# A change to a kernel

A Trainium2 kernel in Tile. Each change is traced through the code before it is run; then its result is given, and at the end why.

## The inputs

From the reference program:

~~~python
D_MODEL = 1024
BATCH = 1
SEQ = 512
DEPTH = 2
GRID_W = 64
CTX_LEN = 256
N_HEADS = 8
N_KV_HEADS = 2
HEAD_DIM = 64
Q_GROUP = N_HEADS // N_KV_HEADS
WINDOW = 128
ATTN_BLOCK = 128
ROPE_THETA = 10000.0
D_SSM = D_MODEL // 2
SSM_GROUP = 16
N_SSM_GROUPS = D_SSM // SSM_GROUP
SSM_STATE = 64
N_EXPERT_GROUPS = 4
EXPERTS_PER_GROUP = 8
N_EXPERTS = N_EXPERT_GROUPS * EXPERTS_PER_GROUP
TOP_K = 2
D_EXPERT = D_MODEL // 2
MOE_BLOCK = 128
Q_W = N_HEADS * HEAD_DIM
KV_W = N_KV_HEADS * HEAD_DIM
D_IN = Q_W + 2 * KV_W + D_SSM + 2 * D_MODEL
EPS = 1e-6
NEG_INF = -1e30
F32 = jnp.float32
kernel_name = 'hybrid_s5_swa_hmoe_prefix'
_drawn_inputs = setup_inputs
def setup_inputs(seed: int = 0) -> dict:
    key = jax.random.key(seed)
    ks = iter(jax.random.split(key, 40))
    nrm = lambda shape: jax.random.normal(next(ks), shape, F32)
    L2 = (DEPTH, 2, N_SSM_GROUPS)
    return {
        'x': nrm((BATCH, SEQ, D_MODEL)),
        'c': nrm((BATCH, D_MODEL)),
        'ctx': nrm((BATCH, CTX_LEN, D_MODEL)),
        'c_ctx': nrm((D_MODEL,)),
        'w_mod': nrm((DEPTH, D_MODEL, 6 * D_MODEL)) * (0.5 * D_MODEL ** -0.5),
        'b_mod': nrm((DEPTH, 6 * D_MODEL)) * 0.01,
        'g_norm1': 1.0 + 0.01 * nrm((DEPTH, D_MODEL)),
        'g_norm2': 1.0 + 0.01 * nrm((DEPTH, D_MODEL)),
        'w_in': nrm((DEPTH, D_MODEL, D_IN)) * D_MODEL ** -0.5,
        'attn_sink': 0.1 * nrm((DEPTH, N_HEADS)),
        'ssm_lam_re': -0.5 + 0.01 * nrm(L2 + (SSM_STATE,)),
        'ssm_lam_im': jnp.pi * jnp.arange(SSM_STATE, dtype=F32) + 0.01 * nrm(L2 + (SSM_STATE,)),
        'ssm_log_dt': jax.random.uniform(next(ks), L2, F32, minval=math.log(1e-3), maxval=math.log(1e-1)),
        'ssm_b_re': nrm(L2 + (SSM_STATE, SSM_GROUP)) * (2 * SSM_GROUP) ** -0.5,
        'ssm_b_im': nrm(L2 + (SSM_STATE, SSM_GROUP)) * (2 * SSM_GROUP) ** -0.5,
        'ssm_c_re': nrm(L2 + (SSM_GROUP, SSM_STATE)) * SSM_STATE ** -0.5,
        'ssm_c_im': nrm(L2 + (SSM_GROUP, SSM_STATE)) * SSM_STATE ** -0.5,
        'ssm_d': nrm((DEPTH, D_SSM)),
        'w_glu': nrm((DEPTH, D_SSM, D_SSM)) * D_SSM ** -0.5,
        'w_br_attn': nrm((DEPTH, Q_W, D_MODEL)) * Q_W ** -0.5,
        'w_br_ssm': nrm((DEPTH, D_SSM, D_MODEL)) * D_SSM ** -0.5,
        'w_out': nrm((DEPTH, D_MODEL, D_MODEL)) * D_MODEL ** -0.5,
        'w_router_group': nrm((DEPTH, D_MODEL, N_EXPERT_GROUPS)) * D_MODEL ** -0.5,
        'w_router_expert': nrm((DEPTH, D_MODEL, N_EXPERTS)) * D_MODEL ** -0.5,
        'w_exp_gate': nrm((DEPTH, N_EXPERTS, D_MODEL, D_EXPERT)) * D_MODEL ** -0.5,
        'w_exp_up': nrm((DEPTH, N_EXPERTS, D_MODEL, D_EXPERT)) * D_MODEL ** -0.5,
        'w_exp_down': nrm((DEPTH, N_EXPERTS, D_EXPERT, D_MODEL)) * D_EXPERT ** -0.5,
        'g_final': 1.0 + 0.01 * nrm((D_MODEL,)),
    }
def setup_inputs(seed=0):
    import zlib
    import numpy as np
    out = dict(_drawn_inputs(seed))
    spreads = {}
    factors = {'b_mod': 3.569,
     'g_norm1': 8.0,
     'g_norm2': 4.457,
     'attn_sink': 8.0,
     'ssm_lam_re': 8.0,
     'ssm_lam_im': 3.062,
     'ssm_log_dt': 3.433,
     'ssm_b_re': 3.676,
     'ssm_b_im': 3.594,
     'ssm_c_re': 3.769,
     'ssm_c_im': 4.125,
     'g_final': 6.238}
    for name, (base, spread) in spreads.items():
        noise = np.random.default_rng([zlib.crc32(name.encode()), seed]).standard_normal(out[name].shape)
        drawn = base * np.exp(spread * noise) if base else spread * noise
        out[name] = __import__('jax').numpy.asarray(drawn.astype(out[name].dtype))
    for name, factor in factors.items():
        out[name] = (out[name] * factor).astype(out[name].dtype)
    return out
~~~

## The kernel

This version passes the check below. Parts that the changes do not touch are left out, as marked.

~~~python
import math
from contextlib import ExitStack
import concourse.bass as bass
import concourse.tile as tile
from concourse import mybir
from concourse.bass import ds
F32 = mybir.dt.float32
F32R = mybir.dt.float32r
BF = mybir.dt.bfloat16
I32 = mybir.dt.int32
AF = mybir.ActivationFunctionType
OP = mybir.AluOpType
AX = mybir.AxisListType
ET = mybir.EngineType
D = 1024
S_LAT = 512
S_CTX = 256
NT = 6
DEPTH = 2
# ... lines 20 to 43 left out
O_U, O_K, O_V, O_Q, O_GS, O_GA = 0, 512, 640, 768, 1280, 2304
# ... lines 45 to 76 left out
def rope_table(np):
# ... lines 78 to 80 left out
    for rc, pos in enumerate((t // 64, t % 64)):
        a = f[:, None] * pos[None, :]
        o[0, :, rc, :] = np.cos(a)
        o[1, :, rc, 0] = -np.sin(a)
        o[1, :, rc, 1] = np.sin(a)
# ... lines 86 to 92 stand in the diff
        for i, f in enumerate(lst):
            items.append(((i + 0.5) / len(lst), n, i, f))
    for _, _, _, f in sorted(items, key=lambda t: t[:3]):
        f()
class K:
    def __init__(self, es, tc, d, dbg=None):
# ... lines 99 to 102 left out
        self.const = ent(tc.tile_pool(name="const", bufs=1))
        self.main = ent(tc.tile_pool(name="main", bufs=1))
        self.temp = ent(tc.tile_pool(name="temp", bufs=N_TEMP))
        self.low = ent(tc.tile_pool(name="low", bufs=N_LOW))
        self.sm = ent(tc.tile_pool(name="sm", bufs=1))
        self.dram = ent(tc.tile_pool(name="scr", bufs=1, space=bass.MemoryType.DRAM))
        self.psum = ent(tc.tile_pool(name="ps", bufs=1, space=bass.MemoryType.PSUM))
    def m4(self, shape, name, dt=F32):
        return self.main.tile(shape, dt, tag="m4", name=name, bufs=N_MAIN)
    def mt(self, shape, name, dt=F32):
        return self.main.tile(shape, dt, tag="mt", name=name, bufs=N_MT)
    def mw(self, shape, name, dt=F32):
        return self.main.tile(shape, dt, tag="mw", name=name, bufs=N_MW)
    def t4(self, shape, name, dt=F32):
        return self.temp.tile(shape, dt, tag="t4", name=name)
# ... lines 118 to 124 stand in the diff
        return self.nc.sync.dma_start(out, in_)
    def st(self, out, in_):
        return self.nc.scalar.dma_start(out, in_)
    def copy(self, out, in_):
# ... lines 129 to 131 left out
        return self.nc.scalar.activation(out, in_, AF.Copy)
    def tap(self, name, ap):
        if name in self.dbg:
            self.nc.sync.dma_start(self.dbg[name], ap)
# ... lines 136 to 149 stand in the diff
        mm(ps, wh, xh, start=start, stop=False)
        mm(ps, wh, xl, start=False, stop=False)
        mm(ps, wl, xh, start=False, stop=stop)
    def setup(self):
        nc, d = self.nc, self.d
        self.cT = self.const.tile([128, 8, 2], F32, name="cT")
        self.dma(self.cT, d["cc"])
        self.c = self.const.tile([128, C_K], F32, name="ctab")
        self.dma(self.c, d["const"][:, :C_K])
        c2 = self.s2k([128, C_N - C_K], "ctab2")
        self.dma(c2, d["const"][:, C_K:])
# ... lines 161 to 170 left out
        cs = self.const.tile([128, 8, 2], F32, name="cs")
# ... lines 172 to 178 left out
    def clear_overflow(self):
        z = self.t4([128, D], "zero")
        self.nc.vector.memset(z, 0.0)
        o = self.ybuf[E_N * CAP:].rearrange("(p a) d -> p a d", p=128)
        self.dma(o, z[:, None, :].to_broadcast([128, NB_MAX * CAP // 128, D]))
    def mod(self, l):
        nc, d = self.nc, self.d
        w = d["w_mod"][l].rearrange("(p k) n -> p k n", k=8)
        md = self.dram.tile([2, 6144], F32, name=f"md{l}")
        rounds = []
        for i in range(3):
            st = {}
# ... lines 191 to 200 left out
                        nc.tensor.matmul(st["ps"][32 * q:32 * q + 32, :512], self.ccT[:, k, :], wt[q // 2][:, q % 2],
                                         start=(k == 0), stop=(k == 7))
            def end(i=i, st=st):
# ... lines 204 to 207 left out
                if i != 1:
                    p0 = 64 if i == 0 else 0
                    gr = self.s2k([128, 512], "grow")
                    for q in range(2):
                        self.dma(gr[p0 + 32 * q:p0 + 32 * q + 32],
                                 dap(d["g_norm1" if i == 0 else "g_norm2"], l * D + q * 512, [[0, 32], [1, 512]]))
                row = self.s2k([128, 512], "modrow")
                nc.vector.tensor_add(row, st["ps"][:, :512], brow)
                if i != 1:
                    nc.vector.scalar_tensor_tensor(row[p0:p0 + 64], row[p0:p0 + 64], 1.0, gr[p0:p0 + 64],
                                                   op0=OP.add, op1=OP.mult)
                for q in range(4):
                    self.st(dap(md, (i * 4 + q) * 512, [[6144, 2], [1, 512]]), row[32 * q:32 * q + 2])
            rounds.append([lambda kk=kk, part=part: part(kk) for kk in range(4)] + [end])
        return rounds, md
    def vrow(self, md, r, v, name, al=None):
# ... lines 224 to 250 stand in the diff
            pv = ps.rearrange("p (k c) -> p k c", k=4)
            if T < 2:
                cs = slice(T * 128, T * 128 + 128)
                parts = [(self.hc[0][hf][:, :, cs], self.hc[1][hf][:, :, cs], pv)]
            else:
                cs = slice((T - 2) * 128, (T - 1) * 128)
                parts = [(self.hl[0][hf * 2 + a][:, :, cs], self.hl[1][hf * 2 + a][:, :, cs], pv[:, 2 * a:2 * a + 2])
                         for a in range(2)]
            for hi, lo, src in parts:
                self.split(src, hi, lo, nc.vector)
    def xl(self, k):
# ... lines 262 to 269 stand in the diff
        if lat:
            pl = self.b1(name + "l")
            for k in range(8):
                self.mm3(pl, (wh[:, k], wl[:, k]), self.xl(k), k == 0, k == 7)
        if ctx:
            pc = self.b1(name + "c")
            for k in range(8):
                self.mm3(pc[:, :256], (wh[:, k], wl[:, k]), self.xc(k), k == 0, k == 7)
        return pl, pc
    def u_tile(self, l, m):
        nc = self.nc
        pl, pc = self.gemm(self.win(l, O_U + m * 128, "wu"), name="pu")
        ut = self.t4([128, 8, 128], "ut")
        nc.vector.tensor_copy(ut[:, :, 32:96], pl.rearrange("p (c s) -> p s c", s=8))
        cv = pc[:, :256].rearrange("p (c s) -> p s c", s=8)
        nc.scalar.activation(ut[:, :, 0:32], cv, AF.Copy)
        nc.scalar.activation(ut[:, :, 96:128], cv, AF.Copy)
        for s in range(8):
            self.st(dap(self.ud, s * 16 * 4096 + m * 8 * 128, [[128, 8], [4096, 16], [1, 128]]), ut[:, s])
    def rope(self, out, ps):
        nc = self.nc
        raw = self.s2k([128, 512], "rraw")
        nc.scalar.activation(raw, ps, AF.Copy)
        sw = self.s2k([128, 512], "rsw")
        nc.vector.stream_shuffle(sw, raw, [(i + 16) % 32 for i in range(32)])
        nc.gpsimd.tensor_mul(sw, sw, self.rt[:, 1])
        nc.vector.tensor_mul(out, ps, self.rt[:, 0])
        nc.vector.tensor_add(out, out, sw)
    def k_tile(self, l):
        pl, pc = self.gemm(self.win(l, O_K, "wk"), name="pk")
        self.kT = self.m4([128, 768], "kT")
        self.copy(self.kT[:, :256], pc[:, :256])
        self.rope(self.kT[:, 256:], pl)
    def v_tile(self, l):
        nc = self.nc
        pl, pc = self.gemm(self.win(l, O_V, "wv"), name="pv")
        vT = self.t4([128, 768], "vT")
        self.copy(vT[:, :256], pc[:, :256])
# ... lines 308 to 314 stand in the diff
    def q_tile(self, l, g, ctx_out):
        if g % 2 == 0:
            self.ql.append(self.m4([128, 2, 512], "qTl"))
        pl, pc = self.gemm(self.win(l, O_Q + g * 128, "wq"), ctx=ctx_out, name="pq")
        if ctx_out:
            self.copy(self.qc[:, g], pc[:, :256])
        self.rope(self.ql[g // 2][:, g % 2], pl)
    def attn_prep(self, l, ctx_out):
        nc = self.nc
        sink = self.sm.tile([128, 8], F32, tag="sink", name="sink")
        self.dma(sink, dap(self.d["attn_sink"], l * 8, [[0, 128], [1, 8]]))
        self.nsink = self.sm.tile([128, 8], F32, tag="nsink", name="nsink")
        nc.vector.tensor_scalar(self.nsink, sink, -1.0, None, op0=OP.mult)
    def attn_alloc(self, ctx_out):
        self.al = [self.m4([128, 2, 512], "al") for _ in range(2)]
        self.ac = self.m4([128, 4, 256], "ac") if ctx_out else None
    def attn_part(self, T, kv):
# ... lines 332 to 337 left out
        if n >= 0:
            def src(g):
                return self.ql[g // 2][:, g % 2, n * 128:n * 128 + 128]
        else:
# ... lines 342 to 348 stand in the diff
        runs = []
        i = 0
        while i < len(keys):
            j = i
            while j + 1 < len(keys) and keys[j + 1] == keys[j] + 1 and (j + 1) % 4 != 0:
                j += 1
            runs.append((i, j))
            i = j + 1
        masks = []
        if n > 0:
            masks.append((keys.index(2 + n - 1), 1))
        if 0 <= n < 3:
            masks.append((keys.index(2 + n + 1), 2))
        P = []
        for hg in range(4):
            hh = kv * 4 + hg
            ps = self.s2("pS")
# ... lines 366 to 371 left out
            for (i, mk) in masks:
                nc.tensor.matmul(ps[:, i * 128:(i + 1) * 128], self.bfc[:, 0], self.bfc[:, mk],
                                 start=False, stop=True, skip_group_check=True)
            nc.vector.tensor_reduce(st[:, 0, hg:hg + 1], ps[:, :ncol], axis=AX.X, op=OP.max, negate=True)
            nc.vector.tensor_scalar(st[:, 1, hg:hg + 1], st[:, 0, hg:hg + 1], 0.125, self.nsink[:, hh:hh + 1],
                                    op0=OP.mult, op1=OP.min)
            p = self.t4([128, 640], "P")
            nc.scalar.activation(p[:, :ncol], ps[:, :ncol], AF.Exp, scale=0.125,
                                 bias=st[:, 1, hg:hg + 1], accum_out=st[:, 2, hg:hg + 1])
            P.append(p)
        nc.vector.tensor_sub(st[:, 3], st[:, 1], self.nsink[:, kv * 4:kv * 4 + 4])
        nc.scalar.activation(st[:, 4], st[:, 3], AF.Exp)
        nc.vector.tensor_add(st[:, 3], st[:, 4], st[:, 2])
        nc.vector.reciprocal(st[:, 3], st[:, 3])
# ... lines 386 to 392 stand in the diff
            self.copy(PT, pt)
            nc.tensor.matmul(po[lo:lo + 64], self.v[:, kt, lo:lo + 64], PT, start=(i == 0), stop=(i == len(keys) - 1))
        if kv == 1:
            pv = po.rearrange("p (g q) -> p g q", g=4)
            if n >= 0:
                for a in range(2):
                    cs = slice(n * 128, n * 128 + 128)
                    self.copy(self.al[a][:, :, cs], pv[:, 2 * a:2 * a + 2])
            else:
                cs = slice(T * 128, T * 128 + 128)
                self.copy(self.ac[:, :, cs], pv)
    def ssm_prep(self, l):
        nc, d = self.nc, self.d
        V = nc.vector
        sm = self.sm
# ... lines 408 to 433 left out
        rt = t32("srt")
# ... lines 435 to 447 left out
        sh, s1, nr, ai, den = t32("ssh"), t32("ss1"), t32("snr"), t32("sai"), t32("sden")
# ... lines 449 to 504 left out
        kd = self.dram.tile([32, 16, 240], F32, name=f"kd{l}")
# ... lines 506 to 524 left out
    def ssm_W(self, s, b, E):
        W = self.mt([128, 2, 4, 8, 16], "sW")
        self.outer(s, W, b * 4, 0, 1, False, E)
        s["W"][b] = W
    def ssm_mats(self, l, s, b):
        nc = self.nc
        V, G = nc.vector, nc.gpsimd
        g0 = b * 4
# ... lines 533 to 539 left out
        G.tensor_mul(a, s["tau"][:, g0:g0 + 4, None].to_broadcast([128, 4, 128]),
# ... lines 541 to 544 left out
        V.scalar_tensor_tensor(a, a, -1.0, a, op0=OP.mult, op1=OP.max)
        nc.scalar.activation(rot[:, 0], a, AF.Sin, scale=-TWO_PI, bias=self.cst[:, 1:2])
        G.tensor_mul(UD[:, 1], s["rho"][:, g0:g0 + 4, None].to_broadcast([128, 4, 128]),
                     self.c[:, None, C_M01:C_M01 + 128].to_broadcast([128, 4, 128]))
        CA = self.mt([128, 2, 4, 8, 16], "sCA")
        self.outer(s, CA, g0, 8, 0, True, V)
        s["mats"][b] = dict(CA=CA, rot=rot, U=UD[:, 0], D0=UD[:, 1], Kf=Kf)
    def ssm_win(self, s, b):
        nc = self.nc
# ... lines 554 to 560 stand in the diff
        s["mats"][b]["Win"] = Win
    def ssm_kern(self, l, s, c):
        nc = self.nc
# ... lines 564 to 570 stand in the diff
                W = s["W"][2 * c + gq]
                for q in range(4):
                    g = g0 + gq * 4 + q
                    for ri in range(2):
                        o = (ri * 32 + g) * 16
                        n = min(32, 1024 - o)
                        nc.tensor.matmul(pk[dr][32 * q:32 * q + n, gq * 128:gq * 128 + 128],
# ... lines 578 to 580 left out
        Kt = self.s2k([128, 2, 15, 16], "Kt")
        kf = pk[0][:, :256].rearrange("p (a s m) -> p a s m", a=2, s=8)
        kr = pk[1][:, :256].rearrange("p (a s m) -> p a s m", a=2, s=8)
        V.tensor_copy(Kt[:, :, 0:7], kf[:, :, 0:7])
        nc.scalar.activation(Kt[:, :, 8:15], kr[:, :, 1:8], AF.Copy)
        tk = self.sm.tile([128, 2, 16], F32, tag="tk", name="tk")
        V.tensor_mul(tk, self.c[:, None, C_ID16:C_ID16 + 16].to_broadcast([128, 2, 16]),
                     s["dd"][:, c * 2:c * 2 + 2, None].to_broadcast([128, 2, 16]))
        V.tensor_add(tk, tk, kf[:, :, 7])
        V.tensor_add(Kt[:, :, 7], tk, kr[:, :, 0])
        kd = s["kd"]
# ... lines 592 to 603 stand in the diff
        self.st(dap(s["kf"], g0 * 128, [[4096, 128], [1, 1024]]), Kf.rearrange("p g c -> p (g c)"))
    def ssm_pre(self, l):
        s = {}
        out = [lambda: s.update(self.ssm_prep(l))]
        for c in range(4):
# ... lines 609 to 614 stand in the diff
        V, G = nc.vector, nc.gpsimd
        ncol = 96 if ctx_out else 64
        m = s["mats"][b]
        U = m["U"]
        pv = self.s2("pV")
# ... lines 620 to 624 left out
        def rt(ri):
            return m["rot"][:, ri].rearrange("p g c -> p (g c)")
        T1 = self.t4([128, 2, 512], "T1")
        T2 = self.t4([128, 2, 512], "T2")
# ... lines 629 to 642 left out
        G.memset(zv[64:128, :, :, 127:128], 0.0)
# ... lines 644 to 646 left out
        X1 = self.t4([128, 2, 4, ncol], "X1")
        X2 = self.t4([128, 2, 4, ncol], "X2")
# ... lines 649 to 652 left out
        m["X"] = X1
    def ssm_out(self, l, s, b, ctx_out):
        nc = self.nc
        ncol = 96 if ctx_out else 64
# ... lines 657 to 663 stand in the diff
            nc.tensor.matmul(o, CA[:, 0, g].rearrange("p s m -> p (s m)"), X[:, 0, g], start=False, stop=False)
            nc.tensor.matmul(o, CA[:, 1, g].rearrange("p s m -> p (s m)"), X[:, 1, g], start=False, stop=True)
        Y = self.s2k([128, 4, ncol], "sY")
        nc.scalar.activation(Y, py[:, :4 * ncol].rearrange("p (g c) -> p g c", g=4), AF.Gelu_apprx_tanh)
        yd = s["yd"]
        self.st(dap(yd, b * 4 * 96, [[32 * 96, 128], [96, 4], [1, ncol]]), Y)
        del s["mats"][b]
    def z_split(self, s, ctx_out):
        nc = self.nc
        ncol = 96 if ctx_out else 64
        s["zl"] = [[self.mt([128, 2, 512], "zl" + "hl"[i], F32R) for _ in range(2)] for i in range(2)]
        if ctx_out:
            s["zc"] = [self.mt([128, 4, 256], "zc" + "hl"[i], F32R) for i in range(2)]
        for k in range(4):
            z = self.t4([128, 8, 96], "z")
            for t in range(8):
                self.dma(z[:, t, :ncol], dap(s["yd"], t * 16 * 3072 + k * 8 * 96, [[96, 8], [3072, 16], [1, ncol]]))
            parts = [(z[:, :, 0:64], s["zl"][0][k // 2][:, k % 2], s["zl"][1][k // 2][:, k % 2])]
            if ctx_out:
                parts.append((z[:, :, 64:96], s["zc"][0][:, k], s["zc"][1][:, k]))
            for src, hi, lo in parts:
                self.split(src.rearrange("p t c -> p c t"), hi.rearrange("p (c t) -> p c t", t=8),
                           lo.rearrange("p (c t) -> p c t", t=8))
    def glu_tile(self, l, s, m, ctx_out):
        nc = self.nc
        if m == 0:
# ... lines 690 to 697 stand in the diff
            todo.append((256, lambda k: (s["zc"][0][:, k], s["zc"][1][:, k]), self.src[:, m]))
        for n, x, dst in todo:
            ps = self.b1("pglu")
            for k in range(4):
                self.mm3(ps[:, :n], (wh[:, k], wl[:, k]), x(k), k == 0, k == 3)
            sg = self.s2k([128, 512], "sg")
            nc.scalar.activation(sg[:, :n], ps[:, :n], AF.Sigmoid)
            zh, zl = x(m)
            nc.gpsimd.tensor_add(dst, zh.bitcast(F32), zl.bitcast(F32))
            nc.vector.tensor_mul(dst, dst, sg[:, :n])
    def halves(self, xl, xc, name):
        out = []
        for x in list(xl) + ([xc] if xc is not None else []):
            hi, lo = self.mt(list(x.shape), name + "h", F32R), self.mt(list(x.shape), name + "l", F32R)
# ... lines 712 to 734 stand in the diff
            nc.vector.tensor_mul(g, pb[:, :n], g)
            if which:
                nc.gpsimd.tensor_add(dst, dst, g)
    def merged_split(self, T):
        hi, lo = self.mw([128, 8, 128], "mlh", F32R), self.mw([128, 8, 128], "mll", F32R)
        if T < 2:
            src = [(self.mc[i][:, :, T * 128:T * 128 + 128], 4) for i in range(2)]
        else:
            src = [(self.ml[i][:, :, (T - 2) * 128:(T - 1) * 128], 2) for i in range(4)]
        k = 0
        for x, n in src:
            self.split(x, hi[:, k:k + n], lo[:, k:k + n], self.nc.vector)
            k += n
# ... lines 748 to 760 stand in the diff
        gt1, G2, sh2 = rows
        xt = self.t4([128, D], "xt")
        self.dma(xt, xsrc(T))
        ps = self.s2("pwo")
        mg = self.merged_split(T)
        for k in range(8):
            st = (mg[0][:, k], mg[1][:, k])
            for n in range(2):
                cs = slice(n * 512, n * 512 + 512)
                wh, wl = self.wo[k]
                self.mm3(ps[:, cs], st, (wh[:, cs], wl[:, cs]), k == 0, k == 7)
        t = self.t4([128, D], "yt")
        nc.vector.tensor_mul(t, ps, gt1)
        nc.gpsimd.tensor_add(xt, xt, t)
        self.st(self.xm[l][T * 128:T * 128 + 128], xt)
        h2 = self.t4([128, D], "h2")
        self.norm_mod(xt, h2, G2, sh2)
# ... lines 778 to 789 stand in the diff
    def route(self, l, lg, nt):
        nc = self.nc
        V = nc.vector
        sm = self.sm
        work = []
        def carve(n):
            if not work or work[-1][1] + n > 1024:
                work.append([self.t4([128, 1024], "rwork"), 0])
# ... lines 798 to 800 left out
        def tl(name, w):
            n = nt
# ... lines 803 to 830 left out
        pr = tl("rpr", [4, 8])
# ... lines 832 to 855 left out
        pc = self.b1("prk")
# ... lines 857 to 883 left out
        for i, src in enumerate((rank, eb[:, None, :].to_broadcast([128, nt, 32]),
                                 db[:, None, :].to_broadcast([128, nt, 32]))):
# ... lines 886 to 920 left out
    def expert_w(self, l, e):
        d = self.d
        out = []
        for nm, per in (("w_exp_gate", 2), ("w_exp_up", 2), ("w_exp_down", 1)):
            w = d[nm][l][ds(e, 1)].rearrange("a (k p) f -> p (a k) f", p=128)
            lst = []
            for i in range(4):
                al = self.m4 if per == 2 and i < 3 or per == 1 and i < 2 else self.mt if per == 2 else self.mw
                t = al([128, per, 1024 // per], "xw")
                self.dma(t, w[:, i * per:(i + 1) * per])
                lst.append(t)
            out.append(lst)
        return out
    def expert(self, W, xT, col, yout):
        nc = self.nc
        wg, wu, wd = W
        pg = self.b1("pgu")
        for k in range(8):
            for i, ws in enumerate((wg, wu)):
                for hf in range(2):
                    nc.tensor.matmul(pg[hf * 64:hf * 64 + 64, i * 256:i * 256 + 256], xT[:, k, col:col + 64],
                                     ws[k // 2][:, k % 2, hf * 256:hf * 256 + 256],
                                     start=(k == 0 and i == 0), stop=(k == 7), skip_group_check=True)
        sg = self.s2k([128, 256], "esg")
# ... lines 945 to 951 stand in the diff
        nc.vector.tensor_copy(hT, pt[:, :256].rearrange("p (j h s) -> p j h s", j=2, h=2))
        py = self.b1("pye")
        for f in range(4):
            for hf in range(2):
                nc.tensor.matmul(py[hf * 64:hf * 64 + 64], hT[:, f % 2, f // 2], wd[f][:, 0, hf * 512:hf * 512 + 512],
                                 start=(f == 0), stop=(f == 3))
        y = self.s2k([128, 512], "ey")
        nc.scalar.activation(y, py, AF.Copy)
        for hf in range(2):
            self.st(yout[:, hf * 512:hf * 512 + 512], y[hf * 64:hf * 64 + 64])
    def moe(self, l, h2d, rt, nt, pre, between=()):
        nc, tc = self.nc, self.tc
        ybuf = self.ybuf
        between = list(between)
        for pr in range(16):
            xg = self.t4([128, D], "xg")
            nc.gpsimd.indirect_dma_start(out=xg, out_offset=None, in_=h2d,
# ... lines 969 to 975 stand in the diff
                self.copy(xT[:, hf * 4:hf * 4 + 4], pt.rearrange("p (k c) -> p k c", k=4))
            for i in range(2):
# ... lines 978 to 985 stand in the diff
        with tc.For_i(0, nblk, 1) as ib:
            ev = nc.values_load(rt["befi"][0:1, ds(ib, 1)], engines=(ET.SP,), min_val=0, max_val=E_N - 1)
            W = self.expert_w(l, ev)
            rel = self.sm.tile([128, 2, nt], F32, tag="orel", name="orel")
            nc.vector.tensor_scalar(rel, rt["slot"], ctr[:, 0:1], None, op0=OP.subtract)
            nc.vector.tensor_scalar(ctr, ctr, float(CAP), None, op0=OP.add)
            pi = self.b1("poi")
            for k in range(2):
                for t in range(nt):
                    R = self.sm.tile([128, 64], F32, tag="rR", name="oR", bufs=2)
                    nc.vector.tensor_scalar(R, self.c[:, C_I64:C_I64 + 64], rel[:, k, t:t + 1], None, op0=OP.is_equal)
                    nc.tensor.matmul(pi[0:64, 0:1], R, self.c[:, C_TOK + t:C_TOK + t + 1],
                                     start=(k == 0 and t == 0), stop=(k == 1 and t == nt - 1))
# ... lines 999 to 1004 left out
            pt = self.b1("poxT")
# ... lines 1006 to 1010 left out
    def combine_tile(self, l, i, T, rt, gt2):
        nc = self.nc
        xt = self.mw([128, D], "xc")
        self.dma(xt, self.xm[l][T * 128:T * 128 + 128])
        ya = []
        for k in range(2):
            y = self.t4([128, D], "ya")
            nc.gpsimd.indirect_dma_start(out=y, out_offset=None, in_=self.ybuf,
                                         in_offset=bass.IndirectOffsetOnAxis(ap=rt["sloti"][:, k, i:i + 1], axis=0))
            ya.append(y)
        nc.scalar.activation(ya[0], ya[0], AF.Copy, scale=rt["w"][:, i, 0:1])
        nc.vector.scalar_tensor_tensor(ya[0], ya[1], rt["w"][:, i, 1:2], ya[0], op0=OP.mult, op1=OP.add)
        nc.vector.tensor_mul(ya[0], ya[0], gt2[T < 2])
        nc.vector.tensor_add(xt, xt, ya[0])
        return xt
    def xin(self, l, T):
        if l:
            return self.xo[T * 128:T * 128 + 128]
        if T < 2:
            return self.d["ctx"][T * 128:T * 128 + 128]
# ... lines 1031 to 1041 stand in the diff
        self.ql = []
        if ctx_out:
# ... lines 1044 to 1050 stand in the diff
            if b < 7:
                ssm.append(lambda b=b: self.ssm_mats(l, s, b + 1))
                ssm.append(lambda b=b: self.ssm_win(s, b + 1))
            ssm.append(lambda b=b: self.ssm_out(l, s, b, ctx_out))
        self.ssm_mats(l, s, 0)
        self.ssm_win(s, 0)
        weave(ssm, dense, fill3[:nf])
        att = [lambda: self.attn_alloc(ctx_out)]
        att += [lambda T=T, kv=kv: self.attn_part(T, kv)
                for T in ([0, 1] if ctx_out else []) + [2, 3, 4, 5] for kv in range(2)]
        h = {}
# ... lines 1062 to 1086 stand in the diff
            nt = len(tiles)
            fill = []
            if not last:
                fill = r0[1] + r0[2]
# ... lines 1091 to 1099 stand in the diff
            lg = self.sm.tile([128, NT, 36], F32, tag="lg", name="lg")
            for i, T in enumerate(tiles):
# ... lines 1102 to 1112 stand in the diff
                self.dma(gf, dap(d["g_final"], 0, [[0, 128], [1, D]]))
                for i, T in enumerate(tiles):
                    xt = self.combine_tile(l, i, T, rt, gt2)
                    o = self.t4([128, D], "fo")
                    nc.vector.scalar_tensor_tensor(o, xt, self.rstd(xt), gf, op0=OP.mult, op1=OP.mult)
# ... lines 1118 to 1123 stand in the diff
                    xt = self.combine_tile(l, i, T, rt, gt2)
                    self.st(self.xo[T * 128:T * 128 + 128], xt)
                    self.norm1_tile(T, xt, rows)
def kernel_body(tc, d, dbg=None, layers=DEPTH):
    with ExitStack() as es:
        K(es, tc, d, dbg).run()
def prepare(inputs):
# ... lines 1131 to 1134 left out
    o["x"] = a["x"].reshape(S_LAT, D)
    o["ctx"] = a["ctx"].reshape(S_CTX, D)
# ... lines 1137 to 1151 left out
    cs = [a[n].transpose(0, 1, 4, 2, 3).reshape(DEPTH, 128, 32, 16) for n in ("ssm_c_re", "ssm_c_im")]
# ... lines 1153 to 1171 left out
~~~

## The check

Each version is built for the chip and then run in the instruction-level simulator with its race detector on. The run must end, and the outputs must be finite and agree with the reference within bounds. A version can fail by a data race, a semaphore race, a deadlock, NaN or inf, wrong values, a read of memory that it has not written, or a refusal by the build. The simulator fills memory that was never written with NaN and refuses most reads of bytes that still belong to an earlier tile. Tile gives a tile its slot at its first write; tiles of one tag take their slots in the order in which the code first writes them, while other ready work may be reordered; a deadlock over slots is found when the kernel is built. The race detector takes semaphore waits and drains, with what follows from them, as order. Queue order serves between TensorE's matmuls and transposes, except in the row-tile case below; on another engine it does not order a compute instruction's write after an earlier compute instruction's read, whatever the distance. It also counts as data races, when nothing orders them, two engines on one PSUM bank and 32-partition quadrant, reads included; two matmuls from different row tiles of one tiling mode into one bank and quadrant; and two Pool instructions in which different Q7 cores both read or both write the same 16 partitions, the cores being counted from each operand's start partition. A wait on an engine's compute instruction covers its earlier compute instructions. Most reads of SBUF or PSUM bytes last written under another tensor's name are refused, padding included.

## Change 1, to the kernel above

~~~diff
--- before.py
+++ after.py
@@ -86,7 +86,7 @@
     return o.reshape(2, 128, S_LAT).transpose(1, 0, 2)
 def dap(ap, off, dims):
     return bass.AP(tensor=ap.tensor, offset=ap.offset + off, ap=[list(x) for x in dims])
-N_MAIN, N_MT, N_MW, N_TEMP, N_LOW, N_PRE = 24, 8, 6, 8, 7, 3
+N_MAIN, N_MT, N_MW, N_TEMP, N_LOW, N_PRE, N_FB = 24, 8, 6, 8, 7, 3, 4
 def weave(*lists):
     items = []
     for n, lst in enumerate(lists):
@@ -118,7 +118,9 @@
     def s2k(self, shape, name, dt=F32):
         return self.low.tile(shape, dt, tag="s2k", name=name)
     def b1(self, name):
-        return self.psum.tile([128, 512], F32, tag="b1", name=name, bufs=4)
+        return self.psum.tile([128, 512], F32, tag="b1", name=name, bufs=2)
+    def a1(self, name):
+        return self.psum.tile([128, 512], F32, tag="a1", name=name, bufs=2)
     def s2(self, name):
         return self.psum.tile([128, 1024], F32, tag="s2", name=name, bufs=2)
     def dma(self, out, in_):
@@ -136,14 +138,19 @@
     def split(self, x, hi, lo, lo_eng=None):
         self.nc.scalar.activation(hi, x, AF.Copy)
         (lo_eng or self.nc.gpsimd).tensor_sub(lo, x, hi.bitcast(F32))
-    def w3(self, src, shape, name, small=False):
-        al = self.s2k if small else self.mw
-        raw = al(shape, name)
+    def w3(self, src, shape, name, eng=None):
+        raw = self.mw(shape, name)
         self.dma(raw, src)
-        hi = al(shape, name + "h", F32R)
-        lo = al(shape, name + "l", F32R)
-        self.split(raw, hi, lo)
+        hi = self.mw(shape, name + "h", F32R)
+        lo = self.mw(shape, name + "l", F32R)
+        self.split(raw, hi, lo, eng)
         return hi, lo
+    def w3h(self, src, name, eng=None):
+        raw = self.s2k([128, 4, 128], name)
+        self.dma(raw, src)
+        w = self.mw([128, 2, 4, 128], name + "s", F32R)
+        self.split(raw, w[:, 0], w[:, 1], eng)
+        return w[:, 0], w[:, 1]
     def mm3(self, ps, w, x, start, stop):
         (wh, wl), (xh, xl) = w, x
         mm = self.nc.tensor.matmul
@@ -224,27 +231,27 @@
         t = (al or self.m4)([128, D], name)
         self.dma(t, dap(md, r * 6144 + v * D, [[0, 128], [1, D]]))
         return t
-    def rstd(self, xt):
-        nc = self.nc
-        st = self.sm.tile([128, 2], F32, tag="rstd", name="rstd", bufs=4)
+    def rstd(self, xt, st=None):
+        nc = self.nc
+        st = st if st is not None else self.sm.tile([128, 2], F32, tag="rstd", name="rstd", bufs=4)
         junk = self.s2k([128, D], "junk", BF)
         nc.scalar.activation(junk, xt, AF.Square, accum_out=st[:, 0:1])
         nc.scalar.activation(st[:, 1:2], st[:, 0:1], AF.Sqrt, scale=1.0 / D, bias=self.cst[:, 0:1])
         nc.vector.reciprocal(st[:, 1:2], st[:, 1:2])
         return st[:, 1:2]
-    def norm_mod(self, xt, out, G, SH):
-        nc = self.nc
-        nc.vector.scalar_tensor_tensor(out, xt, self.rstd(xt), G, op0=OP.mult, op1=OP.mult)
+    def norm_mod(self, xt, out, G, SH, rs=None):
+        nc = self.nc
+        nc.vector.scalar_tensor_tensor(out, xt, self.rstd(xt) if rs is None else rs, G, op0=OP.mult, op1=OP.mult)
         nc.vector.tensor_add(out, out, SH)
     def alloc_hT(self):
         self.hl = [[self.m4([128, 2, 512], "hTl" + "hl"[i], F32R) for _ in range(4)] for i in range(2)]
         self.hc = [[self.m4([128, 4, 256], "hTc" + "hl"[i], F32R) for _ in range(2)] for i in range(2)]
-    def norm1_tile(self, T, xt, rows):
+    def norm1_tile(self, T, xt, rows, rs=None):
         nc = self.nc
         h = self.t4([128, D], "h1")
-        self.norm_mod(xt, h, *rows[T < 2])
+        self.norm_mod(xt, h, *rows[T < 2], rs)
         for hf in range(2):
-            ps = self.b1("ph1")
+            ps = self.a1("ph1")
             for k in range(4):
                 kk = hf * 4 + k
                 nc.tensor.transpose(ps[:, k * 128:k * 128 + 128], h[:, kk * 128:kk * 128 + 128], self.ident)
@@ -262,8 +269,9 @@
         return self.hl[0][k // 2][:, k % 2], self.hl[1][k // 2][:, k % 2]
     def xc(self, k):
         return self.hc[0][k // 4][:, k % 4], self.hc[1][k // 4][:, k % 4]
-    def win(self, l, c0, name):
-        return self.w3(self.d["w_in"][l].rearrange("(k p) n -> p k n", p=128)[:, :, c0:c0 + 128], [128, 8, 128], name)
+    def win(self, l, c0, name, eng=None):
+        return self.w3(self.d["w_in"][l].rearrange("(k p) n -> p k n", p=128)[:, :, c0:c0 + 128], [128, 8, 128], name,
+                       eng=eng)
     def gemm(self, w, lat=True, ctx=True, name="pg"):
         wh, wl = w
         pl = pc = None
@@ -308,7 +316,7 @@
         self.copy(vT[:, 256:], pl)
         self.v = self.m4([128, NT, 128], "v")
         for t0, n in ((0, 2), (2, 4)):
-            ps = self.b1("pvt")
+            ps = self.a1("pvt")
             for t in range(n):
                 nc.tensor.transpose(ps[:, t * 128:t * 128 + 128], vT[:, (t0 + t) * 128:(t0 + t + 1) * 128], self.ident)
             self.copy(self.v[:, t0:t0 + n], ps[:, :n * 128].rearrange("p (t e) -> p t e", t=n))
@@ -342,7 +350,7 @@
             def src(g):
                 return self.qc[:, g, T * 128:T * 128 + 128]
         if kv == 0:
-            self.po = self.b1("po")
+            self.po = self.a1("po")
         po = self.po
         st = self.sm.tile([128, 5, 4], F32, tag="ast", name="ast", bufs=2)
         lo = kv * 64
@@ -386,7 +394,7 @@
         for hg in range(4):
             nc.vector.tensor_scalar(P[hg][:, :ncol], P[hg][:, :ncol], st[:, 3, hg:hg + 1], None, op0=OP.mult)
         for i, kt in enumerate(keys):
-            pt = self.b1("pPT")
+            pt = self.a1("pPT")
             for hg in range(4):
                 nc.tensor.transpose(pt[:, hg * 128:hg * 128 + 128], P[hg][:, i * 128:i * 128 + 128], self.ident)
             PT = self.s2k([128, 512], "PT")
@@ -554,7 +562,7 @@
         W = s["W"].pop(b)
         Win = self.mt([128, 2, 4, 128], "sWin")
         for ri in range(2):
-            pt = self.b1("pWt")
+            pt = self.a1("pWt")
             for g in range(4):
                 nc.tensor.transpose(pt[:, g * 128:g * 128 + 128], W[:, ri, g].rearrange("p s m -> p (s m)"), self.ident)
             self.copy(Win[:, ri], pt.rearrange("p (g c) -> p g c", g=4))
@@ -564,7 +572,7 @@
         V = nc.vector
         g0 = c * 8
         BCf = s["BC"][0].rearrange("p r g m -> p (r g m)")
-        pk = [self.b1("pKf"), self.b1("pKr")]
+        pk = [self.a1("pKf"), self.a1("pKr")]
         for dr in range(2):
             r0 = dr * 64
             for gq in range(2):
@@ -592,12 +600,16 @@
         for q in range(4):
             self.st(dap(kd, (g0 + q) * 3840, [[240, 16], [4 * 3840, 2], [1, 240]]),
                     Kt[32 * q:32 * q + 16].rearrange("p a s m -> p a (s m)"))
+    def ssm_kern2(self, l, s, c):
+        nc = self.nc
+        g0 = c * 8
+        kd = s["kd"]
         KT = self.t4([128, 8, 128], "KT")
         for t in range(8):
             self.dma(KT[t * 16:t * 16 + 16], dap(kd, g0 * 3840 + (7 - t) * 16, [[240, 16], [3840, 8], [1, 128]]))
         Kf = self.t4([128, 8, 128], "Kfs")
         for hf in range(2):
-            pt = self.b1("pKt")
+            pt = self.a1("pKt")
             for g in range(4):
                 nc.tensor.transpose(pt[:, g * 128:g * 128 + 128], KT[:, hf * 4 + g], self.ident)
             self.copy(Kf[:, hf * 4:hf * 4 + 4], pt.rearrange("p (g c) -> p g c", g=4))
@@ -609,6 +621,9 @@
             out.append(lambda c=c: self.ssm_W(s, 2 * c, self.nc.vector))
             out.append(lambda c=c: self.ssm_W(s, 2 * c + 1, self.nc.gpsimd))
             out.append(lambda c=c: self.ssm_kern(l, s, c))
+            if c:
+                out.append(lambda c=c: self.ssm_kern2(l, s, c - 1))
+        out.append(lambda: self.ssm_kern2(l, s, 3))
         return s, out
     def ssm_in(self, l, s, b, ctx_out):
         nc = self.nc
@@ -657,7 +672,7 @@
         m = s["mats"][b]
         Kf = m["Kf"]
         X, U, CA = m["X"], m["U"], m["CA"]
-        py = self.b1("py")
+        py = self.a1("py")
         for g in range(4):
             o = py[:, g * ncol:(g + 1) * ncol]
             nc.tensor.matmul(o, Kf[:, g], U[:, g, 32:32 + ncol], start=True, stop=False)
@@ -690,8 +705,7 @@
             self.sr = [self.m4([128, 2, 512], "sr") for _ in range(2)]
             if ctx_out:
                 self.src = self.m4([128, 4, 256], "src")
-        wh, wl = self.w3(self.d["w_glu"][l].rearrange("(k p) n -> p k n", p=128)[:, :, m * 128:m * 128 + 128],
-                         [128, 4, 128], "wglu", small=True)
+        wh, wl = self.w3h(self.d["w_glu"][l].rearrange("(k p) n -> p k n", p=128)[:, :, m * 128:m * 128 + 128], "wglu")
         todo = [(512, lambda k: (s["zl"][0][k // 2][:, k % 2], s["zl"][1][k // 2][:, k % 2]),
                  self.sr[m // 2][:, m % 2])]
         if ctx_out:
@@ -712,23 +726,27 @@
             self.split(x, hi, lo, self.nc.vector)
             out.append((hi, lo))
         return out
-    def gate_tile(self, l, m, which, x, ctx_out):
+    def gate_tile(self, l, m, which, ctx_out, eng=None):
+        nc = self.nc
+        pl, pc = self.gemm(self.win(l, (O_GS, O_GA)[which] + m * 128, "wg", eng), True, ctx_out, name="pg")
+        for ps, n, o in ((pl, 512, 0), (pc, 256, 512)):
+            if ps is not None:
+                g = self.s2k([128, 512], "gs")
+                nc.scalar.activation(g[:, :n], ps[:, :n], AF.Sigmoid)
+                self.st(self.gd[which][m, :, o:o + n], g[:, :n])
+    def br_tile(self, l, m, which, x, ctx_out, eng=None):
         nc, d = self.nc, self.d
         if which == 0 and m == 0:
             self.ml = [self.m4([128, 2, 512], "mgl") for _ in range(4)]
             self.mc = [self.mt([128, 4, 256], "mgc") for _ in range(2)] if ctx_out else None
-        w = self.win(l, (O_GS, O_GA)[which] + m * 128, "wg")
-        bh, bl = self.w3(d[("w_br_ssm", "w_br_attn")[which]][l].rearrange("(k p) n -> p k n", p=128)
-                         [:, :, m * 128:m * 128 + 128], [128, 4, 128], "wbr", small=True)
-        todo = [(512, True, lambda k: (x[k // 2][0][:, k % 2], x[k // 2][1][:, k % 2]), self.ml[m // 2][:, m % 2])]
+        bh, bl = self.w3h(d[("w_br_ssm", "w_br_attn")[which]][l].rearrange("(k p) n -> p k n", p=128)
+                          [:, :, m * 128:m * 128 + 128], "wbr", eng)
+        todo = [(512, 0, lambda k: (x[k // 2][0][:, k % 2], x[k // 2][1][:, k % 2]), self.ml[m // 2][:, m % 2])]
         if ctx_out:
-            todo.append((256, False, lambda k: (x[2][0][:, k], x[2][1][:, k]), self.mc[m // 4][:, m % 4]))
-        for n, lat, st, dst in todo:
-            pl, pc = self.gemm(w, lat, not lat, name="pg")
-            g = dst
-            if which:
-                g = self.s2k([128, 512], "gate")[:, :n]
-            nc.scalar.activation(g, (pl if lat else pc)[:, :n], AF.Sigmoid)
+            todo.append((256, 512, lambda k: (x[2][0][:, k], x[2][1][:, k]), self.mc[m // 4][:, m % 4]))
+        for n, o, st, dst in todo:
+            g = dst if which == 0 else self.s2k([128, 512], "gate")[:, :n]
+            self.dma(g, self.gd[which][m, :, o:o + n])
             pb = self.b1("pbr")
             for k in range(4):
                 self.mm3(pb[:, :n], (bh[:, k], bl[:, k]), st(k), k == 0, k == 3)
@@ -748,13 +766,12 @@
         return hi, lo
     def load_wo(self, l, k):
         src = self.d["w_out"][l].rearrange("(k p) n -> p k n", p=128)
-        al = self.m4 if k < 6 else self.mt
-        hi, lo = al([128, D], "woh", F32R), al([128, D], "wol", F32R)
+        hi, lo = self.m4([128, D], "woh", F32R), self.m4([128, D], "wol", F32R)
         for n in range(2):
             cs = slice(n * 512, n * 512 + 512)
             raw = self.s2k([128, 512], "wor")
             self.dma(raw, src[:, k, cs])
-            self.split(raw, hi[:, cs], lo[:, cs])
+            self.split(raw, hi[:, cs], lo[:, cs], self.nc.vector if k % 2 else None)
         return hi, lo
     def out_tile(self, l, i, T, rows, lg, h2d, xsrc):
         nc = self.nc
@@ -778,12 +795,12 @@
         self.st(h2d[i * 128:i * 128 + 128], h2)
         hT = self.t4([128, 8, 128], "h2T")
         for hf in range(2):
-            pt = self.b1("ph2")
+            pt = self.a1("ph2")
             for k in range(4):
                 kk = hf * 4 + k
                 nc.tensor.transpose(pt[:, k * 128:k * 128 + 128], h2[:, kk * 128:kk * 128 + 128], self.ident)
             self.copy(hT[:, hf * 4:hf * 4 + 4], pt.rearrange("p (k c) -> p k c", k=4))
-        pl = self.b1("plg")
+        pl = self.a1("plg")
         for k in range(8):
             nc.tensor.matmul(pl[:, :36], hT[:, k], self.wr[:, k], start=(k == 0), stop=(k == 7))
         nc.vector.tensor_copy(lg[:, i], pl[:, :36])
@@ -945,7 +962,7 @@
         nc.scalar.activation(sg, pg[:, :256], AF.Silu)
         hm = self.s2k([128, 256], "ehm")
         nc.vector.tensor_mul(hm, pg[:, 256:512], sg)
-        pt = self.b1("pht")
+        pt = self.a1("pht")
         for j in range(2):
             nc.tensor.transpose(pt[:, j * 128:j * 128 + 128], hm[:, j * 128:j * 128 + 128], self.ident)
         hT = self.s2k([128, 2, 2, 64], "ehT")
@@ -969,7 +986,7 @@
                                          in_offset=bass.IndirectOffsetOnAxis(ap=rt["idx"][:, pr:pr + 1], axis=0))
             xT = self.t4([128, 8, 128], "xT")
             for hf in range(2):
-                pt = self.b1("pxT")
+                pt = self.a1("pxT")
                 for k in range(4):
                     kk = hf * 4 + k
                     nc.tensor.transpose(pt[:, k * 128:k * 128 + 128], xg[:, kk * 128:kk * 128 + 128], self.ident)
@@ -978,8 +995,9 @@
                 e = pr * 2 + i
                 W = pre.pop(e) if e in pre else self.expert_w(l, e)
                 self.expert(W, xT, i * 64, ybuf[e * CAP:(e + 1) * CAP])
-            if between and pr >= 1:
-                between.pop(0)()
+            if pr:
+                for f in between[(pr - 1) * len(between) // 13:pr * len(between) // 13]:
+                    f()
         ctr = self.sm.tile([128, 1], F32, tag="octr", name="octr")
         nc.vector.memset(ctr, float(E_N * CAP))
         nblk = nc.values_load(rt["befi"][0:1, NB_MAX:NB_MAX + 1], min_val=0, max_val=NB_MAX)
@@ -1031,11 +1049,7 @@
         return self.d["x"][(T - 2) * 128:(T - 1) * 128]
     def mixer(self, l, s, fill3):
         ctx_out = l < DEPTH - 1
-        self.ud = self.dram.tile([128, 4096], F32, name=f"ud{l}")
-        for m in range(4):
-            self.u_tile(l, m)
-        if l == 0:
-            self.clear_overflow()
+        self.gd = [self.dram.tile([8, 128, 768], F32, name=f"gd{l}_{i}") for i in range(2)]
         self.rt = self.m4([128, 2, 512], "rtab")
         self.dma(self.rt, self.d["rope"])
         self.attn_prep(l, ctx_out)
@@ -1044,7 +1058,8 @@
             self.qc = self.m4([128, 4, 256], "qTc")
         dense = [lambda: self.k_tile(l), lambda: self.v_tile(l)]
         dense += [lambda g=g: self.q_tile(l, g, ctx_out) for g in range(4)]
-        nf = len(fill3) * 4 // 5
+        dense += [lambda m=m: self.gate_tile(l, m, 0, ctx_out) for m in range(8)]
+        nf = len(fill3) * N_FB // 5
         ssm = []
         for b in range(8):
             ssm.append(lambda b=b: self.ssm_in(l, s, b, ctx_out))
@@ -1062,25 +1077,34 @@
         def half(w):
             h[w] = self.halves(*((self.sr, self.src if ctx_out else None) if w == 0 else (self.al, self.ac)), "sa"[w])
         dense = [lambda: self.z_split(s, ctx_out)] + [lambda m=m: self.glu_tile(l, s, m, ctx_out) for m in range(4)]
-        dense += [lambda: half(0)] + [lambda m=m: self.gate_tile(l, m, 0, h[0], ctx_out) for m in range(8)]
+        dense += [lambda: half(0)] + [lambda m=m: self.br_tile(l, m, 0, h[0], ctx_out) for m in range(8)]
+        dense += [lambda m=m: self.gate_tile(l, m, 1, ctx_out, self.nc.vector if m % 2 else None) for m in range(8)]
+        if l == 0:
+            dense.insert(6, self.clear_overflow)
         weave(att, dense)
         half(1)
-        weave([lambda m=m: self.gate_tile(l, m, 1, h[1], ctx_out) for m in range(8)], fill3[nf:])
+        self.wo = []
+        weave([lambda m=m: self.br_tile(l, m, 1, h[1], ctx_out, self.nc.vector) for m in range(8)], fill3[nf:],
+              [lambda k=k: self.wo.append(self.load_wo(l, k)) for k in range(8)])
     def run(self):
         nc, d = self.nc, self.d
         self.setup()
         r0, md = self.mod(0)
         for f in r0[0]:
             f()
+        xs = []
+        for T in range(NT):
+            xt = self.m4([128, D], "x0")
+            self.dma(xt, self.xin(0, T))
+            xs.append(xt)
         s, pre = self.ssm_pre(0)
-        for f in pre:
-            f()
+        pre.pop(0)()
+        rs = self.sm.tile([128, NT, 36], F32, tag="lg", name="rs6")
+        rs = [self.rstd(xt, rs[:, T, 0:2]) for T, xt in enumerate(xs)]
+        rows = {c: (self.vrow(md, int(c), 1, "G1", self.mt), self.vrow(md, int(c), 0, "SH1", self.mt)) for c in (True, False)}
         self.alloc_hT()
-        rows = {c: (self.vrow(md, int(c), 1, "G1"), self.vrow(md, int(c), 0, "SH1")) for c in (True, False)}
         for T in range(NT):
-            xt = self.t4([128, D], "x0")
-            self.dma(xt, self.xin(0, T))
-            self.norm1_tile(T, xt, rows)
+            self.norm1_tile(T, xs[T], rows, rs[T])
         for l in range(DEPTH):
             last = l == DEPTH - 1
             tiles = list(range(2, NT)) if last else list(range(NT))
@@ -1091,9 +1115,14 @@
                 r1, md1 = self.mod(1)
                 for r in r1:
                     fill += r
+            self.ud = self.dram.tile([128, 4096], F32, name=f"ud{l}")
+            us = [lambda m=m: self.u_tile(l, m) for m in range(4)]
+            if l == 0:
+                weave(us, pre)
+            else:
+                weave(us)
             self.mixer(l, s, fill)
             self.tap(f"mg{l}", self.ml[0])
-            self.wo = [self.load_wo(l, k) for k in range(8)]
             self.wr = self.sm.tile([128, 8, 36], F32, tag="wr", name="wr")
             self.dma(self.wr, d["w_rt"][l].rearrange("(k p) n -> p k n", p=128))
             h2d = self.dram.tile([nt * 128, D], F32, name=f"h2d{l}")
@@ -1102,11 +1131,11 @@
                 if T in (0, 2):
                     rows = tuple(self.vrow(md, int(T < 2), v, f"row{v}") for v in (2, 4, 3))
                 self.out_tile(l, i, T, rows, lg, h2d, lambda T, l=l: self.xin(l, T))
-            pre = {e: self.expert_w(l, e) for e in range(N_PRE)}
+            early = {e: self.expert_w(l, e) for e in range(N_PRE)}
             rt = self.route(l, lg, nt)
             self.tap(f"idx{l}", rt["idx"])
-            s, between = (None, []) if last else self.ssm_pre(1)
-            self.moe(l, h2d, rt, nt, pre, between)
+            s1, pre = (None, []) if last else self.ssm_pre(1)
+            self.moe(l, h2d, rt, nt, early, pre)
             gt2 = {c: self.vrow(md, int(c), 5, "gt2", self.mt) for c in ((True, False) if not last else (False,))}
             if last:
                 gf = self.m4([128, D], "gf")
@@ -1118,6 +1147,7 @@
                     self.st(d["out"][(T - 2) * 128:(T - 1) * 128], o)
             else:
                 md = md1
+                s = s1
                 self.alloc_hT()
                 rows = {c: (self.vrow(md, int(c), 1, "G1"), self.vrow(md, int(c), 0, "SH1")) for c in (True, False)}
                 for i, T in enumerate(tiles):
~~~

### Trace

1. The hunks, in the diff's order.
- `N_FB = 4`; `b1` goes from 4 to 2 bufs; a new PSUM tag `a1` has 2 bufs.
- `w3` loses `small` and gains an engine; `w3h` puts the raw half in `s2k` and both splits in one `mw` tile.
- `rstd`, `norm_mod` and `norm1_tile` take optional statistics; `ph1` moves to `a1`.
- `win` takes an engine. `pvt`, `po`, `pPT`, `pWt`, `pKf`, `pKr`, `pKt`, `py`, `ph2`, `plg`, `pht` and `pxT` move to `a1`.
- `ssm_kern` is cut into `ssm_kern` and `ssm_kern2`; `ssm_pre` emits 17 items.
- `glu_tile` uses `w3h`. `gate_tile` stores its sigmoid to DRAM `gd`; `br_tile` reloads and multiplies.
- `load_wo` puts all 16 tiles in `m4` and alternates the subtracting engine.
- `moe` spreads its `between` list by slices.
- `mixer` allocates `gd`, places `clear_overflow` in the dense list and weaves `load_wo`.
- `run` loads six x tiles into `m4`, keeps statistics in the `lg` tag, takes rows from `mt`, weaves `u_tile` with `pre`, and renames `early` and `s1`.

2. PSUM space. `b1` takes 2 banks, `a1` takes 2, and `s2` takes 2 × 2 = 4. The sum is 8 banks, and the Trainium skill's page "PSUM — Partial Sum Buffer" gives 8 per partition. It fits exactly, as 4 + 4 did.

3. Can `b1` starve? `gemm` holds `pl` and `pc` together, which fills both slots. Their readers are a copy, `rope`, `ut` or a sigmoid; none needs a third `b1`. `br_tile` holds `pbr` alone and its gate arrives by DMA. `expert` holds `pgu`, later `pye`; the transpose between them is `pht` in `a1`. In the printed lines `route` names one, `prk`. The overflow loop names `poi` and `poxT`, with some lines left out.
The open case is `mod`, whose `st["ps"]` spans five woven items and whose allocation is left out. Its readers slice it as `st["ps"][:, :512]`, which on a 512-wide tile would be redundant and on the 1024-wide `s2` is needed. In `s2`, `pV` takes the other slot. No cycle shows in printed lines.

4. Can `a1` starve? `po` is held from kv = 0 through kv = 1 of one T. `pPT` uses the other slot one key at a time: transposes, `self.copy(PT, pt)`, matmul. Woven with `att` are `z_split`, `glu_tile`, `half(0)`, `br_tile`, `gate_tile` and, in layer 0, `clear_overflow`, none of which takes `a1`. The next `po` follows the last reader of the former in program order. `ssm_kern` takes two at once, `pKf` and `pKr`; both are read into `Kt` and `tk` without a further `a1`. `ssm_kern2` then takes `pKt` singly. In `moe` the interleave is by whole functions, so `pKf` and `pKr` wait only for earlier `pxT` or `pht`. In `out_tile`, `ph2` twice and then `plg` form a chain that drains.

5. `ssm_win` under `a1`: two `pWt` tiles per b are each copied to `Win`, which is an `mt` tile. A question arises from `mt`: eight `sW` tiles would fill all 8 slots before `CA` and `Win` ask for theirs. The same eight precede the expert weights of pairs 13 to 15 and of the overflow loop in the passing code, which also need `mt`. A pure count would refuse that code, so this count does not describe the real lifetime. The diff leaves W, `CA` and `Win` in their tag and order. What does change is that transposes hoisted ahead of their copies now find 2 banks instead of 4. If the code needed more than 2 of these tiles live at once, a slot cycle would appear. The printed lines do not decide it, so it stays as residual risk.

6. `m4`, attention phase of layer 0. `hl` and `hc` are 12, `kT`, `v`, `ql` and `qc` are 5, `al` and `ac` are 3, `sr` and `src` are 3: 23. `rtab` ends after the last `rope`. `ml` wants 4 at `br_tile` m = 0, and `half(0)` has by then read `sr` and `src`, which frees 3: 20 + 4 = 24. The former gate phase had the same peak, also with hT still needed by the second gates.
Second branch phase: all `gate_tile` calls precede it, so hT is free, and `half(1)` frees `al` and `ac`. What is left is `ml` 4 + `wo` 16 = 20. Rows in `out_tile` add 3: 23. At T = 2 the new rows wait on the old ones, whose readers are traced earlier. The 24 early expert tiles wait on `wo`, released by the output tiles.

7. `mt` elsewhere. `halves` takes 6 with ctx and `mc` 2: 8. For the second halves, h[0] is dead after the eighth first-branch tile. `wo` leaving `mt` only relieves it. The four start rows in `mt` are read by `norm1_tile` before any `sW` is traced, because only `pre.pop(0)()`, the prep, ran earlier.

8. Start of `run`. Six `x0` tiles, 12 hT tiles and three from `ssm_prep` (`sC`, `sB`, `spw`) make 21 of `m4`. `rs` is [128, 6, 36], the same size as `lg`; slice `rs[:, T, 0:2]` gets column 0 by `accum_out` and column 1 by Sqrt and reciprocal before `norm_mod` reads it. The comprehension reads `rs` before the name is rebound. Its last readers precede the first write of `lg`. `*rows[T < 2], rs` fills G, SH and rs in order.

9. `gd`. The write is `self.gd[which][m, :, o:o + n]` with o, n = 0, 512 and 512, 256. The read in `br_tile` uses the same pairs. Last trip m = 7 is inside [8, 128, 768]. In layer 1 `pc` is None and `todo` has only the first pair, so the unwritten 256 columns are never read. The first gates are traced in the ssm weave and the second ones before the last weave, so each write precedes its read. The page on DMA says a queue does not order a dependent DMA and a completion wait does; `gd` is a tracked DRAM tile, so that wait is generated.
For which = 0 the DMA lands in `dst`, then `tensor_mul(g, pb, g)` works in place. For which = 1 it lands in `s2k`, is multiplied and added. This is the former arithmetic.

10. `ssm_kern2`. c = 0 is traced after kern of 1, c = 2 after kern of 3, and c = 3 last. Each reads groups g0 to g0+7 of `kd`, written by its own `ssm_kern` q = 0..3 with a = 0, 1. The highest window is 7·16 + 128 = 240, the row length. `kf` is read only after the whole weave.

11. `moe` slices with 17 items: pr = 1 gives [0:1], pr = 7 gives [7:9], pr = 13 gives [15:17]. All run once and in order. An empty list gives empty slices.

12. Names. `self.ud` is made before `u_tile` in both layers; `s = s1` precedes layer 1's mixer; `early` is popped in `moe` while `pre` is the between list. `clear_overflow` is traced in layer 0's mixer, before any expert or combine. `self.wo` is appended in k order, since `weave` keeps each list's order.

13. Operands. `w3h` slices w[:, 0] and w[:, 1] are [128, 4, 128] F32R in SBUF, legal for the scalar copy and the vector or Pool subtraction. Every new Pool operand starts at partition 0. No new Pool operand is in PSUM. The `mw` peak in a gate is 3 per tile of 6, and a branch takes 1.

14. Weighing. No data race, unwritten read, index fault or changed arithmetic was found. The riskiest new access is the DRAM round trip through `gd`, closed by the matching `[m, :, o:o + n]` on both sides. The remaining doubt is a build-time slot cycle from the halved PSUM tags, around `ssm_win` and the unseen `mod` allocation. The forecast is a pass, with deadlock as the runner-up.

Verdict before the run: it passes the check (chance of passing: 75 in 100).

### Result

The version passed the check.

## Why change 1 passed

A near version produced NaN or inf:

~~~text
NonfiniteError: kf1_6509 has 65536 nan elements, 100%
~~~

From that version to this one:

~~~diff
--- before.py
+++ after.py
@@ -996,6 +996,7 @@
                 W = pre.pop(e) if e in pre else self.expert_w(l, e)
                 self.expert(W, xT, i * 64, ybuf[e * CAP:(e + 1) * CAP])
-            if between and pr >= 1:
-                between.pop(0)()
+            if pr:
+                for f in between[(pr - 1) * len(between) // 13:pr * len(between) // 13]:
+                    f()
         ctr = self.sm.tile([128, 1], F32, tag="octr", name="octr")
         nc.vector.memset(ctr, float(E_N * CAP))
~~~

The easiest place to break was the growth of the `ssm_pre` list. Splitting `ssm_kern` takes it from 1 + 4·3 = 13 items to 17, the last two being `ssm_kern2` for c = 2 and c = 3. In layer 0 `weave(us, pre)` runs every item, but layer 1's list is drained inside `moe` of layer 0.

The near version kept `if between and pr >= 1: between.pop(0)()`. Over pr = 1 to 15 that makes 15 calls, enough for 13 items but not for 17. The last item called is `ssm_kern` for c = 3. Both remaining `ssm_kern2` calls are dropped without an error, so groups 16 to 31 of layer 1's `kf` are never stored.

The message names `kf1_6509` with 65536 NaN elements, 100%. That is 128 · 4 · 128, likely the four groups of one `ssm_mats` load; the load itself is left out.

The passing version slices `between[(pr - 1) * len(between) // 13:pr * len(between) // 13]`. The slices join end to end and reach `len(between)` at pr = 13, whatever the length. The deciding rule comes from the code, that every deferred item must be called. The checker's NaN fill makes the omission visible.

On a chip. No chip run of this version is shown, and a pass in the simulator leaves that open.

The trace in hindsight. The forecast was right. Step 11 decided it: recounted with 17 items, pr = 1 gives [0:1], pr = 7 gives [7:9], pr = 13 gives [15:17], and later slices are empty. It did not say what one call per pair would have lost. 

Step 3 rested on the left-out allocation in `mod`. Step 5 left a slot-cycle doubt around `ssm_win` open, and the printed lines do not explain why its `mt` count is harmless. The result settles both for this build: halving the PSUM tags produced no cycle.

To carry over. When a change splits deferred work into more list items, count the items against the calls made by every loop that drains the list. A drain that pops one item per trip silently drops the tail once the list is longer than the trips.
